# Reordering of the value projection, pool mixing and first output-projection slice around the recurrent core, with new filler amounts and one scratch tile moved to another tag

A Trainium2 kernel in Tile, reviewed for correctness before it was run.

## The reference

~~~python
import jax, jax.numpy as jnp
from jax import lax
import numpy as np
D_MODEL = 2048
BATCH = 1
SEQ = 256
DEPTH = 1
MIX_WIDTH = D_MODEL
POOL_WIDTH = MIX_WIDTH // 2
RWKV_WIDTH = MIX_WIDTH - POOL_WIDTH
POOL_WINDOWS = (2, 4, 8, 16)
N_POOL_GROUPS = len(POOL_WINDOWS)
POOL_GROUP = POOL_WIDTH // N_POOL_GROUPS
HEAD_SIZE = 64
N_RWKV_HEADS = RWKV_WIDTH // HEAD_SIZE
D_DECAY_LORA = 64
D_AAA_LORA = 64
D_MV_LORA = 32
D_GATE_LORA = 160
D_FF = 4 * D_MODEL
D_PLE = 256
NORM_EPS = 1e-6
GN_EPS = 64e-5
SHIFT_WIDTH = 3 * RWKV_WIDTH + D_DECAY_LORA + D_AAA_LORA + D_GATE_LORA
IN_WIDTH = POOL_WIDTH + SHIFT_WIDTH
kernel_name = "hymba_pool_rwkv7_hybrid"
def rms_norm(x, g):
    xf = x.astype(jnp.float32)
    y = xf * lax.rsqrt(jnp.mean(xf * xf, axis=-1, keepdims=True) + NORM_EPS)
    return (y * g.astype(jnp.float32)).astype(x.dtype)
def token_shift(z, mu):
    zf = z.astype(jnp.float32)
    z_prev = jnp.pad(zf, ((0, 0), (1, 0), (0, 0)))[:, :-1]
    return zf + (z_prev - zf) * mu.astype(jnp.float32)
def causal_multiscale_pool(u):
    B, T, _ = u.shape
    uf = u.astype(jnp.float32).reshape(B, T, N_POOL_GROUPS, POOL_GROUP)
    cs = jnp.cumsum(uf, axis=1)
    t = jnp.arange(T)
    outs = []
    for gi, win in enumerate(POOL_WINDOWS):
        c = cs[:, :, gi]
        lagged = jnp.pad(c, ((0, 0), (win, 0), (0, 0)))[:, :T]
        cnt = jnp.minimum(t + 1, win).astype(jnp.float32)[None, :, None]
        outs.append((c - lagged) / cnt - uf[:, :, gi])
    return jnp.stack(outs, axis=2)
def wkv7_scan(r, decay, k, v, a_vec, b_vec):
    B, T, H, N = r.shape
    xs = tuple(jnp.swapaxes(z, 0, 1) for z in (r, decay, k, v, a_vec, b_vec))
    def step(S, inp):
        r_t, w_t, k_t, v_t, a_t, b_t = inp
        sa = jnp.einsum('bhij,bhj->bhi', S, a_t)
        S = S * w_t[:, :, None, :] + sa[..., None] * b_t[:, :, None, :] + v_t[..., None] * k_t[:, :, None, :]
        y = jnp.einsum('bhij,bhj->bhi', S, r_t)
        return S, y
    S0 = jnp.zeros((B, H, N, N), jnp.float32)
    _, y = lax.scan(step, S0, xs)
    return jnp.swapaxes(y, 0, 1)
def rwkv7_time_mix(zr, zk, zv, zw, za, zg, zvr, v_first, w0, w_up, a0, a_up, g_up,
                   v0, v_up, k_k, k_a, r_k, gn_g, gn_b):
    f32 = jnp.float32
    B, T, _ = zr.shape
    H, N = N_RWKV_HEADS, HEAD_SIZE
    r = zr
    k = zk
    v = zv
    w = -jax.nn.softplus(-(w0.astype(f32) + jnp.tanh(zw) @ w_up.astype(f32))) - 0.5
    decay = jnp.exp(-jnp.exp(w))
    a = jax.nn.sigmoid(a0.astype(f32) + za @ a_up.astype(f32))
    g = jax.nn.sigmoid(zg) @ g_up.astype(f32)
    if zvr is None:
        v_first = v
    else:
        v = v + (v_first - v) * jax.nn.sigmoid(v0.astype(f32) + zvr @ v_up.astype(f32))
    hs = lambda z: z.reshape(B, T, H, N)
    kk = hs(k * k_k.astype(f32))
    kk = kk / jnp.maximum(jnp.linalg.norm(kk, axis=-1, keepdims=True), 1e-12)
    k = k * (1.0 + (a - 1.0) * k_a.astype(f32))
    r_h, k_h, v_h, a_h = hs(r), hs(k), hs(v), hs(a)
    y = wkv7_scan(r_h, hs(decay), k_h, v_h, -kk, kk * a_h)
    mu = jnp.mean(y, axis=-1, keepdims=True)
    var = jnp.mean(jnp.square(y - mu), axis=-1, keepdims=True)
    y = (y - mu) * lax.rsqrt(var + GN_EPS) * gn_g.astype(f32).reshape(H, N) + gn_b.astype(f32).reshape(H, N)
    y = y + jnp.sum(r_h * k_h * r_k.astype(f32), axis=-1, keepdims=True) * v_h
    return y.reshape(B, T, RWKV_WIDTH) * g, v_first
def setup_inputs(seed: int = 0) -> dict:
    key = jax.random.key(seed)
    ks = iter(jax.random.split(key, 40))
    f32 = jnp.float32
    def nrm(shape, scale):
        return jax.random.normal(next(ks), shape, f32) * scale
    def unif(shape, lo, hi):
        return jax.random.uniform(next(ks), shape, f32, minval=lo, maxval=hi)
    L, Lm1, D, R = DEPTH, DEPTH - 1, D_MODEL, RWKV_WIDTH
    return {
        "x": nrm((BATCH, SEQ, D), 1.0),
        "p": nrm((DEPTH, BATCH, SEQ, D_PLE), 1.0),
        "attn_norm": 1.0 + nrm((L, D), 0.02),
        "w_in": nrm((L, D, IN_WIDTH), D ** -0.5),
        "mu_shift": unif((L, SHIFT_WIDTH), 0.0, 1.0),
        "w_vres_dn": nrm((Lm1, D, D_MV_LORA), D ** -0.5),
        "mu_vres": unif((Lm1, D_MV_LORA), 0.0, 1.0),
        "v0": nrm((Lm1, R), 0.5),
        "v_up": nrm((Lm1, D_MV_LORA, R), D_MV_LORA ** -0.5),
        "pool_w": nrm((L, N_POOL_GROUPS, POOL_GROUP, POOL_GROUP), POOL_GROUP ** -0.5),
        "pool_scale": 0.5 + nrm((L, POOL_WIDTH), 0.1),
        "w0": unif((L, R), -4.0, 1.0),
        "w_up": nrm((L, D_DECAY_LORA, R), D_DECAY_LORA ** -0.5),
        "a0": nrm((L, R), 0.3),
        "a_up": nrm((L, D_AAA_LORA, R), D_AAA_LORA ** -0.5),
        "g_up": nrm((L, D_GATE_LORA, R), D_GATE_LORA ** -0.5),
        "k_k": 0.85 + nrm((L, R), 0.05),
        "k_a": 1.0 + nrm((L, R), 0.05),
        "r_k": nrm((L, N_RWKV_HEADS, HEAD_SIZE), 0.1),
        "gn_g": 1.0 + nrm((L, R), 0.02),
        "gn_b": nrm((L, R), 0.02),
        "w_out": nrm((L, MIX_WIDTH, D), MIX_WIDTH ** -0.5),
        "mlp_norm": 1.0 + nrm((L, D), 0.02),
        "w_ffn_up": nrm((L, D, D_FF), D ** -0.5),
        "w_ffn_down": nrm((L, D_FF, D), D_FF ** -0.5),
        "ple_norm": 1.0 + nrm((L, D), 0.02),
        "w_ple_gate": nrm((L, D, D), D ** -0.5),
        "w_ple_proj": nrm((L, D_PLE, D), D_PLE ** -0.5),
        "final_norm": 1.0 + nrm((D,), 0.02),
    }
def reference(x, p, attn_norm, w_in, mu_shift, w_vres_dn, mu_vres, v0, v_up, pool_w, pool_scale,
              w0, w_up, a0, a_up, g_up, k_k, k_a, r_k, gn_g, gn_b, w_out, mlp_norm, w_ffn_up,
              w_ffn_down, ple_norm, w_ple_gate, w_ple_proj, final_norm):
    B, T, _ = x.shape
    R = RWKV_WIDTH
    o_w = 3 * R
    o_a = o_w + D_DECAY_LORA
    o_g = o_a + D_AAA_LORA
    v_first = None
    for i in range(DEPTH):
        h = rms_norm(x, attn_norm[i])
        if i == 0:
            z = h @ w_in[0]
        else:
            z = h @ jnp.concatenate([w_in[i], w_vres_dn[i - 1]], axis=1)
        z_pool = z[..., :POOL_WIDTH]
        zs = token_shift(z[..., POOL_WIDTH:IN_WIDTH], mu_shift[i])
        zvr = None if i == 0 else token_shift(z[..., IN_WIDTH:], mu_vres[i - 1])
        d = causal_multiscale_pool(z_pool)
        pool_out = jnp.einsum('btgc,gcd->btgd', d, pool_w[i].astype(jnp.float32)).reshape(B, T, POOL_WIDTH)
        pool_out = pool_out * pool_scale[i].astype(jnp.float32)
        rwkv_out, v_first = rwkv7_time_mix(
            zs[..., :R], zs[..., R:2 * R], zs[..., 2 * R:o_w], zs[..., o_w:o_a], zs[..., o_a:o_g], zs[..., o_g:],
            zvr, v_first, w0[i], w_up[i], a0[i], a_up[i], g_up[i],
            None if i == 0 else v0[i - 1], None if i == 0 else v_up[i - 1],
            k_k[i], k_a[i], r_k[i], gn_g[i], gn_b[i])
        mix = jnp.concatenate([pool_out, rwkv_out], axis=-1).astype(x.dtype)
        x = x + mix @ w_out[i]
        h2 = rms_norm(x, mlp_norm[i])
        x = x + jnp.square(jax.nn.relu(h2 @ w_ffn_up[i])) @ w_ffn_down[i]
        gate = jax.nn.sigmoid(rms_norm(x, ple_norm[i]) @ w_ple_gate[i])
        x = x + gate * (p[i] @ w_ple_proj[i])
    return rms_norm(x, final_norm)
_drawn_inputs = setup_inputs
def setup_inputs(seed=0):
    import zlib
    import numpy as np
    out = dict(_drawn_inputs(seed))
    spreads = {}
    factors = {'attn_norm': 3.654,
     'k_k': 47.686,
     'k_a': 2.773,
     'gn_g': 155.484,
     'gn_b': 165.842,
     'mlp_norm': 10.407,
     'ple_norm': 200.0,
     'final_norm': 20.332,
     'p': 8.0,
     'pool_scale': 6.216,
     'w_ple_gate': 8.0,
     'w_ple_proj': 8.0}
    for name, (base, spread) in spreads.items():
        noise = np.random.default_rng([zlib.crc32(name.encode()), seed]).standard_normal(out[name].shape)
        drawn = base * np.exp(spread * noise) if base else spread * noise
        out[name] = __import__('jax').numpy.asarray(drawn.astype(out[name].dtype))
    for name, factor in factors.items():
        out[name] = (out[name] * factor).astype(out[name].dtype)
    return out
~~~

## The kernel before

This version passed the check below.

Parts that the change does not touch are left out, as marked.

~~~python
import math
from contextlib import ExitStack
import concourse.bass as bass
import concourse.tile as tile
from concourse import mybir
from concourse._compat import with_exitstack
from concourse.masks import make_block_diagonal, make_identity, make_upper_triangular
F32 = mybir.dt.float32
F32R = mybir.dt.float32r
AF = mybir.ActivationFunctionType
ALU = mybir.AluOpType
AX = mybir.AxisListType
PSUM = bass.MemoryType.PSUM
T = 256
D = 2048
NK = D // 128
FF = 8192
NORM_EPS = 1e-6
GN_EPS = 64e-5
WDEC = math.exp(-0.5)
WINDOWS = (2, 4, 8, 16)
NSPLIT = 2
PARAM_COLS = {}
# ... lines 24 to 32 left out
NPAR = _o
# ... lines 34 to 53 left out
):
    nc = tc.nc
    const = ctx.enter_context(tc.tile_pool(name="const", bufs=1))
    wp = ctx.enter_context(tc.tile_pool(name="wp", bufs=3))
    act = ctx.enter_context(tc.tile_pool(name="act", bufs=1))
    psm = ctx.enter_context(tc.tile_pool(name="psm", bufs=3, space=PSUM))
    rctx = ctx.enter_context(ExitStack())
    psr = rctx.enter_context(tc.tile_pool(name="psr", bufs=5, space=PSUM))
    mc = rctx.enter_context(tc.tile_pool(name="mc", bufs=1))
    more = []
    def mm_bank(name):
        if more:
            turns["mm"] += 1
            if turns["mm"] % 4 == 0:
                return more[0].tile([128, 512], F32, tag="mmx", name=name)
        return psm.tile([128, 512], F32, tag="mm", name=name)
    def rw_bank(name):
        return psr.tile([128, 512], F32, tag="rw", name=name)
    par_sb = const.tile([128, NPAR], F32, name="par_sb")
# ... lines 73 to 76 left out
    eps_n = const.tile([128, 1], F32, name="eps_n")
    warm = const.tile([128, 1], F32, name="warm")
# ... lines 79 to 81 left out
    eps_g = const.tile([128, 1], F32, name="eps_g")
    nc.vector.memset(eps_g, GN_EPS)
    ident = const.tile([128, 128], F32, name="ident")
    make_identity(nc, ident)
    ones = const.tile([128, 128], F32, name="ones")
    nc.vector.memset(ones, 1.0)
    cmask = mc.tile([128, 128], F32, name="cmask")
    rmask = mc.tile([128, T], F32, name="rmask")
    states = [mc.tile([128, 2, 4, 64], F32, name=f"state{i}") for i in range(2)]
    make_block_diagonal(nc, cmask, 64)
    cen = mc.tile([128, 128], F32, name="cen")
    nc.vector.scalar_tensor_tensor(cen, cmask, -1.0 / 64.0, ident, op0=ALU.mult, op1=ALU.add)
    jsel = mc.tile([128, 46], F32, name="jsel")
# ... lines 95 to 99 left out
    cmask1 = mc.tile([128, 128], F32, name="cmask1")
# ... lines 101 to 104 left out
    edge = mc.tile([128, 4, 16], F32, name="edge")
# ... lines 106 to 109 left out
    def make_bands():
        wband = mc.tile([128, 4, 272], F32, tag="wband", name="wband")
# ... lines 112 to 121 left out
    omu = mc.tile([128, m1 - m0], F32, name="omu")
    nc.vector.tensor_scalar(omu, par_sb[:, m0:m1], -1.0, 1.0, op0=ALU.mult, op1=ALU.add)
    oka = mc.tile([128, 8], F32, name="oka")
# ... lines 125 to 128 left out
    def ring(tag, dt, name):
        if extra:
            turns[tag] += 1
            if turns[tag] % 4 == 0:
                return extra[0].tile([128, 1024], dt, tag=f"{tag}x", name=name)
        return wp.tile([128, 1024], dt, tag=tag, name=name)
# ... lines 135 to 162 left out
    def gemm_cols(src, acts, name, consume, hooks=()):
# ... lines 164 to 184 left out
        consume(banks)
    def gemm_toks(src, acts, name, consume, kps=None, hooks=(), banks=None, begin=True, end=True):
        banks = [mm_bank(f"{name}_b{i}") for i in range(2)] if banks is None else banks
        kps = list(range(src.shape[0])) if kps is None else kps
# ... lines 189 to 214 left out
    def advance():
# ... lines 216 to 219 left out
        except StopIteration:
            queue.pop(0)
            return 0.0
    def fill(us):
        while us > 0 and queue:
            us -= advance()
    def finish(gen):
        while any(g is gen for g in queue):
            advance()
    def queued(gen):
        queue.append(gen)
        return gen
    def run(gen):
        for _ in gen:
            pass
    def a8(slot, name, dt=F32):
        return act.tile([128, 2048], dt, tag=f"a{slot}", name=name)
    def rms_stat(srcs, name):
        s4 = const.tile([128, 2, 2], F32, tag="s4", bufs=2, name=f"s4_{name}")
        for tt in range(2):
            for hf in range(2):
                junk = fp.tile([128, 1024], F32, tag="t", bufs=2, name=f"junk_{name}{tt}{hf}")
# ... lines 242 to 244 left out
        ss = const.tile([128, 2], F32, tag="ss", bufs=2, name=f"ss_{name}")
        nc.vector.tensor_tensor(ss, s4[:, :, 0], s4[:, :, 1], op=ALU.add)
        return ss
    def rms_inv(ss, name):
        rs = const.tile([128, 2], F32, tag="rs", bufs=2, name=f"rs_{name}")
# ... lines 250 to 257 left out
    rp = rctx.enter_context(tc.tile_pool(name="rp", bufs=1))
    def e4(tag):
        return rp.tile([128, 4, T], F32, tag=tag, name=f"{tag}_t")
    hsel = mc.tile([128, 128], F32, name="hsel")
# ... lines 262 to 264 left out
    qmask = mc.tile([128, 8, 32], F32, name="qmask")
# ... lines 266 to 282 left out
    xq = [rp.tile([128, 2, 4, T], F32, tag="AR", bufs=2, name=f"xq{i}") for i in range(2)]
# ... lines 284 to 289 left out
    def squares(q):
        xr_ = xq[q // 2][:, q % 2]
        sq = rp.tile([128, 4, T], F32, tag=f"q{q}", name=f"sqx{q}")
# ... lines 293 to 296 left out
    def load_wag(tag, k0, n, eng=nc.sync):
        wr = rp.tile([128, n, 288], F32, tag=tag, name=f"wag{k0}")
# ... lines 299 to 335 left out
    rs1 = const.tile([128, 2], F32, tag="rs", bufs=2, name="rs_n1")
    with tc.high_priority(30000):
        nc.scalar.activation(rs1, sbank[:, 0:2], AF.Sqrt, bias=eps_n, scale=1.0 / D)
        nc.vector.reciprocal(rs1, rs1)
        s_bc = mc.tile([128, 4, 272], F32, tag="wband", name="s_bc")[:, 0, 0:T]
        s_ps = rw_bank("s_ps")[:, 0:T]
        dgs = rp.tile([128, 2, 128], F32, tag="gu", name="dgs")
# ... lines 343 to 364 left out
    zf = mc.tile([128, 3, T], F32, name="zf")
    zwa, zg, zg2 = zf[:, 0], zf[:, 1], zf[0:64, 2]
    def wag_out():
        wagS = rp.tile([128, 576], F32, tag="SC", bufs=2, name="wagS")
# ... lines 369 to 384 left out
        nc.scalar.activation(zf[32:64, 2, :], zf[0:32, 2, :], AF.Copy)
    def z_product(i, tag, mu_name, gi, hooks=()):
        box = []
        def consume(banks):
# ... lines 389 to 393 left out
            box.append(dst)
        return box, queued(gemm_cols(w_in[i + gi], hT, f"{tag}{gi}", consume, hooks))
    def pair_tile(tag, name, **kw):
        t_ = rp.tile([128, 2, 512], F32R, tag=tag, name=name, **kw)
# ... lines 398 to 414 left out
    def prod3(o, lh, ll, rh, rl, first=True, last=True):
        nc.tensor.matmul(o, lh, rh, start=first, stop=False, skip_group_check=True)
        nc.tensor.matmul(o, lh, rl, start=False, stop=False, skip_group_check=True)
        nc.tensor.matmul(o, ll, rh, start=False, stop=last, skip_group_check=True)
    ybuf = a8(1, "ybuf")
    def yb(gi, i):
        if gi == 0:
            return ybuf[:, i * 1024 : (i + 1) * 1024].rearrange("p (a t) -> p a t", a=4)
        return e4(("tF", "tB")[i])
    LO, HI = slice(0, 64), slice(64, 128)
    u_rows, v_rows = (LO, HI), (HI, LO)
    a_slot, r_slot = (0, 1), (1, 0)
    pcs = rp.tile([128, 2, 4, 4], F32, tag="pc", name="pcs")
    def rwkv_lora(gi):
        raw = rp.tile([128, 512], F32, tag="tF", name=f"wa{gi}")
        nc.sync.dma_start(raw, wa_up[:, gi * 512 : (gi + 1) * 512])
        st = {}
        sg, aa = e4("tA"), e4("tD")
        for half in range(2):
            if half:
                fill(0.7)
            bw, ba = rw_bank("lw"), rw_bank("la")
            for bk, r in ((bw, slice(0, 64)), (ba, slice(64, 128))):
# ... lines 438 to 447 left out
        P, EI = e4("tA"), e4("tC")
# ... lines 449 to 454 left out
    def rwkv_k(gi, st, zk):
        P, EI, aa = st["P"], st["EI"], st["aa"]
        sq, kkn, k2 = e4("tF"), e4("tB"), e4("tE")
        with tc.high_priority(30000):
            for p in range(4):
                nc.scalar.activation(sq[:, p, :], zk[:, p, :], AF.Square, scale=col("k_k", 4 * gi + p))
        nc.scalar.activation(warm, sq[:, 3, 0:1], AF.Sqrt)
        fill(6.4)
        nb = head_sums(sq, "kkn", 8)
        rn = rp.tile([128, 32], F32, tag="rn", name=f"rn{gi}")
        rnq = rp.tile([128, T], F32, tag="sq", name=f"rnq{gi}")
        with tc.high_priority(30000):
# ... lines 467 to 471 left out
            )
        fill(4.6)
        rnb = head_spread(rnq, "rnb")
        for p in range(4):
# ... lines 476 to 484 left out
        AR = rp.tile([128, 4, 4, 2, 64], F32, tag="AR", bufs=2, name=f"AR{gi}")
        BK = rp.tile([128, 4, 4, 2, 64], F32, tag="BK", name=f"BK{gi}")
# ... lines 487 to 513 left out
    def rwkv_scores(gi, st, cs=(0, 1, 2, 3)):
        AR, BK = st["AR"], st["BK"]
        if 0 in cs:
            st["SC"] = rp.tile([128, 2, 4, 8, 64], F32, tag="SC", bufs=2, name=f"SC{gi}")
        SC = st["SC"]
        cm = (cmask, cmask1)[gi].rearrange("s (k t) -> s k t", k=2)
        for c in cs:
            if c:
                fill(2.6)
            bks = [rw_bank(f"sc{e}") for e in range(2)]
            for p in range(4):
# ... lines 525 to 537 left out
    def rwkv_sources(gi, st):
        BK, pc = st["BK"], st["pc"]
        for c in range(3):
            for p in range(4):
                bkc = BK[:, p, c].rearrange("p i t -> p (i t)")
                nc.scalar.activation(bkc, bkc, AF.Copy, scale=pc[:, p, c : c + 1])
        fill(5.0)
        if gi:
            q2, q3 = (rp.tile([128, n, 4, 128], F32, tag=tg, name=f"BKt1{tg}") for tg, n in (("q2", 2), ("q3", 1)))
            BKt = [q2[:, 0], q2[:, 1], q3[:, 0]]
        else:
            b3 = rp.tile([128, 3, 4, 128], F32, tag="BKt", name="BKt0")
# ... lines 550 to 558 left out
    def inverse(sts):
        AT, X, tmp = (
            rp.tile([128, 32, 32], F32, tag=tg, name=nm) for nm, tg in (("AT", "tB"), ("X", "tD"), ("tmp", "tE"))
# ... lines 562 to 582 left out
        T1G = rp.tile([128, 32, 32], F32, tag="tB", name="T1G")
# ... lines 584 to 595 left out
    def rwkv_merge(sts):
        T1G = sts[0]["T1G"]
        pairs = [(solved(gi, st), slice(gi * 64, gi * 64 + 32), slice(gi * 64 + 32, gi * 64 + 64)) for gi, st in enumerate(sts)]
        for hf in range(2):
# ... lines 600 to 604 left out
            for a_, top, low in pairs:
                nc.scalar.activation(T1G[low, hf * 16 : hf * 16 + 16].rearrange("t u j -> t (u j)"), b[low, :], AF.Copy)
        fill(2.6)
        for hf in range(2):
            b = rw_bank("qm")
            for u in range(16):
                uu = hf * 16 + u
                for a_, top, low in pairs:
                    nc.tensor.matmul(b[top, u * 32 : u * 32 + 32], T1G[low, uu, :], a_[low, uu, 32:64], start=True, stop=True)
            for a_, top, low in pairs:
                nc.scalar.activation(
                    a_[top, hf * 16 : hf * 16 + 16, 32:64], b[top, :].rearrange("j (u t) -> j u t", t=32), AF.Copy
                )
    def bonus_sums(gi, st):
        nb = head_sums(st["rk"], "bsum", 1)
        st["bs"] = rp.tile([128, T], F32, tag="sq", name=f"bs{gi}")
        with tc.high_priority(30000):
            nc.scalar.activation(st["bs"], nb, AF.Copy)
    def bonus(st, zv):
        bon = st["rk"]
        for p, b in enumerate(head_spread(st["bs"], "bon")):
            with tc.high_priority(30000):
                nc.vector.tensor_tensor(bon[:, p, :], b, zv[:, p, :], op=ALU.mult)
    def rwkv_values(gi, st, zv):
        bonus(st, zv)
        if gi:
            uv = a8(0, "UV1").rearrange("s (c h i) -> s c h i", c=4, h=8)
            UV = [uv[:, c] for c in range(4)]
        else:
            uvs = [rp.tile([128, 2, 8, 64], F32, tag=f"q{i}", name=f"UV0_{i}") for i in range(2)]
            UV = [uvs[c // 2][:, c % 2] for c in range(4)]
        for tt in range(2):
            b = rw_bank("vt")
            for p in range(4):
                nc.tensor.matmul(b[:, p * 128 : (p + 1) * 128], zv[:, p, tt * 128 : (tt + 1) * 128], cen, start=True, stop=True)
            for i in range(2):
                nc.scalar.activation(flat3(UV[2 * tt + i])[v_rows[gi]], b[i * 64 : (i + 1) * 64, :], AF.Copy)
        st["UV"] = UV
    def rwkv_core(sts):
        Rs = rp.tile([128, 2, 8, 64], F32, tag="tD", name="R")
        yss = [rp.tile([128, 2, 8, 64], F32, tag=tg, name=f"ys{gi}") for gi, tg in enumerate(("tE", "zv"))]
        SCs, UVs, ARs, BKts = ([st[k] for st in sts] for k in ("SC", "UV", "AR", "BKt"))
        def half(b, rows, part):
            return b[rows, part * 256 : part * 256 + 256]
        def direct(bs, c, p):
            for e in range(2):
                for gi in range(2):
                    h = 2 * p + e
                    nc.tensor.matmul(
                        half(bs[e], u_rows[gi], 0)[:, p * 64 : p * 64 + 64],
                        SCs[gi][v_rows[gi], a_slot[gi], c, h, :], UVs[gi][c][v_rows[gi], h, :],
                        start=p == 0, stop=c == 0, skip_group_check=True,
                    )
        def through_state(c, cur, bs, part):
            for p in range(4):
                for gi, e in ((0, 0), (1, 1), (1, 0), (0, 1)):
                    r = slice(e * 64, e * 64 + 64)
                    nc.tensor.matmul(
                        half(bs[e], (u_rows, v_rows)[part][gi], part)[:, p * 64 : p * 64 + 64],
                        ARs[gi][r, p, c, (a_slot, r_slot)[part][gi], :], cur[r, gi, p, :],
                        start=False, stop=False, skip_group_check=True,
                    )
        def by_parity(t_):
            return t_.rearrange("s (p e) i -> s e p i", e=2)
        def quarter(b):
            return b.rearrange("s (p i) -> s p i", i=64)
        bs = [rw_bank(f"dy{e}") for e in range(2)]
        for p in range(4):
            direct(bs, 0, p)
        norms = []
        for c in range(4):
            cur, nxt = states[c % 2], states[(c + 1) % 2]
            if c > 0:
                through_state(c, cur, bs, 0)
            R = Rs[:, c % 2]
            with tc.high_priority(30000):
                for e in range(2):
                    nc.scalar.activation(by_parity(R)[:, e], quarter(half(bs[e], slice(0, 128), 0)), AF.Copy)
                if 0 < c < 3:
                    nc.vector.tensor_tensor(nxt, cur, pcs[:, :, :, c : c + 1].to_broadcast([128, 2, 4, 64]), op=ALU.mult)
            if c > 0:
                through_state(c, cur, bs, 1)
            fill(1.5)
            us = rw_bank("us")
            bn = [rw_bank(f"dy{e}") for e in range(2)] if c < 3 else None
            for h in range(8):
                for gi in range(2):
                    nc.tensor.matmul(
                        us[u_rows[gi], h * 64 : h * 64 + 64], SCs[gi][u_rows[gi], a_slot[gi], c, h, :], R[u_rows[gi], h, :],
                        start=True, stop=True,
                    )
                if c < 3 and h % 2:
                    direct(bn, c + 1, h // 2)
            with tc.high_priority(30000):
                nc.scalar.activation(flat3(UVs[0][c])[LO], us[LO, :], AF.Copy)
                nc.vector.tensor_copy(flat3(UVs[1][c])[HI], us[HI, :])
            fill(1.5)
            if c < 3:
                for gi in range(2):
                    for h in range(8):
                        e, p = h % 2, h // 2
                        o = gi * 256 + p * 64
                        nc.tensor.matmul(
                            us[e * 64 : e * 64 + 64, o : o + 64], BKts[gi][c][:, p, e * 64 : e * 64 + 64], UVs[gi][c][:, h, :],
                            start=True, stop=True,
                        )
                add = us.rearrange("j (g p i) -> j g p i", g=2, i=64)
                with tc.high_priority(30000):
                    if c == 0:
                        nc.scalar.activation(nxt, add, AF.Copy)
                    else:
                        nc.vector.tensor_tensor(nxt, nxt, add, op=ALU.add)
            for h in range(8):
                p, e = h // 2, h % 2
                for gi in range(2):
                    nc.tensor.matmul(
                        half(bs[e], v_rows[gi], 1)[:, p * 64 : p * 64 + 64], SCs[gi][:, r_slot[gi], c, h, :], UVs[gi][c][:, h, :],
                        start=False, stop=True, skip_group_check=True,
                    )
            for gi in range(2):
                rows = slice(c % 2 * 64, c % 2 * 64 + 64)
                for e in range(2):
                    nc.scalar.activation(by_parity(yss[gi][rows, c // 2])[:, e], quarter(half(bs[e], v_rows[gi], 1)), AF.Copy)
            bs = bn
            if c < 3:
                fill(1.8)
            if c % 2:
                norms.append([group_norm(gi, c // 2, yss[gi][:, c // 2]) for gi in range(2)])
        return norms
    def flat3(t_):
        return t_.rearrange("s h i -> s (h i)")
    def group_norm(gi, tt, ysb):
        with tc.high_priority(25000):
            vs = rp.tile([128, 8], F32, tag="gv", bufs=2, name=f"gv{gi}{tt}")
            sq = rp.tile([128, 8, 64], F32, tag="sq", name=f"sqy{gi}{tt}")
            nc.scalar.activation(sq, ysb, AF.Square)
            nc.vector.tensor_reduce(vs, sq, axis=AX.X, op=ALU.add)
            nc.scalar.activation(vs, vs, AF.Sqrt, bias=eps_g, scale=1.0 / 64.0)
            nc.vector.reciprocal(vs, vs)
# ... lines 744 to 754 left out
    def gate_load(gi):
        raw = rp.tile([128, 768], F32, tag="gu", name=f"gu{gi}")
        nc.sync.dma_start(raw[:, 0:512], g_up[0:128, gi * 512 : (gi + 1) * 512])
        for half in range(2):
            c0 = gi * 512 + half * 256
            nc.sync.dma_start(raw[half * 32 : half * 32 + 32, 512:768], g_up[128:160, c0 : c0 + 256])
        return raw
    def rwkv_gates(raw):
        banks = [rw_bank("gt") for half in range(2)]
        for p in range(4):
            o = banks[p // 2][:, p % 2 * T : (p % 2 + 1) * T]
            nc.tensor.matmul(o, raw[:, p * 128 : (p + 1) * 128], zg, start=p % 2 == 0, stop=False, skip_group_check=True)
        for j in range(2):
            for half in range(2):
                r = slice(half * 32, half * 32 + 32)
                nc.tensor.matmul(
                    banks[half][:, j * T : (j + 1) * T], raw[r, 512 + j * 128 : 640 + j * 128], zg2[r],
                    start=False, stop=True, skip_group_check=True,
                )
        return banks
# ... lines 775 to 781 left out
    def pool_in(i, banks):
        zt = rp.tile([128, 2, 512], F32, tag="zr" if i else "zk", name=f"zt{i}")
# ... lines 784 to 786 left out
        return zt
    def pool_chunk(i, zt):
        ds_ = []
        for wi in range(2):
            g = 2 * i + wi
            bank = rw_bank(f"pd{g}")
            for ct in range(2):
                c = slice(wi * 256 + ct * 128, wi * 256 + ct * 128 + 128)
                nc.tensor.matmul(
                    bank[:, ct * T : ct * T + 144], zt[:, 0, c], wband[:, g, 0:144],
                    start=ct == 0, stop=False, skip_group_check=True,
                )
                nc.tensor.matmul(
                    bank[:, ct * T + 128 : ct * T + T], zt[:, 1, c], wband[:, g, 144:272],
                    start=False, stop=True, skip_group_check=True,
                )
            dh, dl = pair_tile((("tA", "tC"), ("q0", "q1"))[i][wi], f"d{g}")
            split_sb(dh, dl, bank)
            ds_.append([t_.rearrange("p (a t) -> p a t", a=2) for t_ in (dh, dl)])
        return ds_
    def pool_weights(i):
        praw = load_raw(pool_w[i].rearrange("p w k n -> p (w k n)"), 1024, f"pw{i}")
        t_ = rp.tile([128, 2, 2, 512], F32R, tag=("BK", "AR")[i], bufs=1 + i, name=f"pws{i}")
        for wi in range(2):
            split_sb(t_[:, wi, 0], t_[:, wi, 1], praw[:, wi * 512 : (wi + 1) * 512])
        return [(t_[:, wi, 0], t_[:, wi, 1]) for wi in range(2)]
    def pool_mix(i, ds_, pws):
        mp = a8((2, 5)[i], f"mp{i}", F32R)
        with tc.high_priority(30000):
            for wi in range(2):
                wh, wl = pws[wi]
                g = 2 * i + wi
                dh, dl = ds_[wi]
# ... lines 820 to 822 left out
                for ct in range(2):
                    j = 2 * wi + ct
                    src = bank[:, ct * T : (ct + 1) * T]
                    h_ap = mp[:, j * T : (j + 1) * T]
                    nc.scalar.activation(h_ap, src, AF.Copy, scale=col("pool_scale", 2 * g + ct))
                    nc.vector.scalar_tensor_tensor(
                        mp[:, 1024 + j * T : 1024 + (j + 1) * T], src, col("pool_scale", 2 * g + ct), h_ap.bitcast(F32),
                        op0=ALU.mult, op1=ALU.subtract,
                    )
        return mp
    zk0, p_zk0 = z_product(4, "zk", "mu_k", 0)
    zr0, p_zr0 = z_product(2, "zr", "mu_r", 0)
    zv0, p_zv0 = z_product(6, "zv", "mu_v", 0)
    zk1, p_zk1 = z_product(4, "zk", "mu_k", 1)
    zr1, p_zr1 = z_product(2, "zr", "mu_r", 1)
    zv1, p_zv1 = z_product(6, "zv", "mu_v", 1)
    pool, mixes, xr = [], [], []
    p_zp0 = queued(gemm_toks(w_in[0], hT, "zp0", lambda banks: pool.append(pool_in(0, banks))))
    p_zp1 = queued(gemm_toks(w_in[1], hT, "zp1", lambda banks: pool.append(pool_in(1, banks))))
    def mix(k):
        m, j = mixes[k // 4], k % 4
        return m[:, j * T : (j + 1) * T], m[:, 1024 + j * T : 1024 + (j + 1) * T]
    def residual(banks, n):
        for tt in range(2):
            xs = xr[tt][:, n * 512 : (n + 1) * 512]
            with tc.high_priority(30000):
                nc.vector.tensor_tensor(xs, banks[tt], xs, op=ALU.add)
    fill(3.0)
    wag_out()
    fill(14.0)
    st0 = rwkv_lora(0)
    finish(p_zk0)
    wband = make_bands()
    rwkv_k(0, st0, zk0[0])
    finish(p_zr0)
    rwkv_r(0, st0, zr0[0])
    fill(7.0)
    rwkv_scores(0, st0)
    rwkv_sources(0, st0)
    bonus_sums(0, st0)
    finish(p_zv0)
    fill(4.0)
    st1 = rwkv_lora(1)
    rwkv_values(0, st0, zv0[0])
    finish(p_zk1)
    rwkv_k(1, st1, zk1[0])
    finish(p_zr1)
    rwkv_r(1, st1, zr1[0])
    fill(7.0)
    rwkv_scores(1, st1)
    sts = (st0, st1)
    beside += [inverse(sts), 1.0, 0.0]
    rwkv_sources(1, st1)
    bonus_sums(1, st1)
    finish(p_zv1)
    gu = gate_load(0)
    fill(4.0)
    rwkv_values(1, st1, zv1[0])
    while beside:
        fill(1.0)
    rwkv_merge(sts)
    fill(3.0)
    norms = rwkv_core(sts)
    finish(p_zp1)
    xr.extend(a8(3 + tt, f"x{tt}") for tt in range(2))
    for tt in range(2):
        nc.sync.dma_start(xr[tt], x[tt * 128 : (tt + 1) * 128, :])
    YTs = [yb(gi, 1) for gi in range(2)]
    pws = [pool_weights(i) for i in range(2)]
    ds0 = pool_chunk(0, pool[0])
    for gi in range(2):
        group_out(gi, 0, norms[0][gi], YTs[gi])
    ds1 = pool_chunk(1, pool[1])
    mixes.append(pool_mix(0, ds0, pws[0]))
    o0 = [mm_bank(f"o0_b{i}") for i in range(2)]
    p_o0 = [queued(gemm_toks(w_out[0], mix, "o0", None, kps, (), o0, kps[0] == 0, False)) for kps in ((0, 1), (2, 3))]
    fill(1.4)
    for gi in range(2):
        group_out(gi, 1, norms[1][gi], YTs[gi])
    mixes.append(pool_mix(1, ds1, pws[1]))
    mgs = []
    for gi in range(2):
        banks = rwkv_gates(gu)
        if gi == 0:
            gu = gate_load(1)
        mgs.append(a8(gi, f"mg{gi}", F32R))
        rwkv_out(YTs[gi], sts[gi]["rk"], banks, mgs[gi])
        fill(3.0)
    finish(p_o0[0])
    finish(p_o0[1])
    mixes += mgs
    order.close()
    rctx.close()
    fp = ctx.enter_context(tc.tile_pool(name="fp", bufs=1))
    extra.append(fp)
    more.append(ctx.enter_context(tc.tile_pool(name="psx", bufs=1, space=PSUM)))
    psw = ctx.enter_context(tc.tile_pool(name="psw", bufs=2, space=PSUM))
    def wide_bank(name):
        return psw.tile([128, 2, 512], F32, tag="wide", name=name)
    def gemm_wide(src, acts, name, consume):
        for half in range(2):
            bank = wide_bank(f"{name}_w{half}")
            for kq in range(4):
                raw = load_raw(src[half, kq].rearrange("p a n -> p (a n)"), 1024, f"{name}{half}_{kq}")
                for a, (wh, wl) in enumerate(split_w(raw, f"{name}{half}_{kq}")):
                    for b in range(2):
                        k = kq * 4 + 2 * a + b
                        hl = acts(k)
                        for ct in range(2):
                            c = slice(b * 256 + ct * 128, b * 256 + ct * 128 + 128)
                            nc.tensor.matmul(
                                bank[:, ct, :].rearrange("p (s t) -> p s t", s=2), wh[:, c], hl,
                                start=k == 0, stop=False, skip_group_check=True,
                            )
                            nc.tensor.matmul(
                                bank[:, ct, 0:T], wl[:, c], hl[:, 0, :], start=False, stop=k == 15, skip_group_check=True
                            )
            consume(half, bank)
    def transposed(name):
        hl = fp.tile([128, 2, NK, T], F32R, tag="h2", name=name)
        h, l = hl[:, 0], hl[:, 1]
        def part(norm, n):
            for j2 in range(2 * n, 2 * n + 2):
                if j2 % 2 == 0:
                    b = wide_bank(f"{name}t")
                for jj in range(2):
                    j = 2 * j2 + jj
                    for tt in range(2):
                        nc.tensor.transpose(
                            b[:, j2 % 2, jj * T + tt * 128 : jj * T + (tt + 1) * 128], xr[tt][:, j * 128 : (j + 1) * 128], ident
                        )
                for jj in range(2):
                    j = 2 * j2 + jj
                    src = b[:, j2 % 2, jj * T : (jj + 1) * T]
                    nc.scalar.activation(h[:, j, :], src, AF.Copy, scale=col(norm, j))
                    nc.vector.scalar_tensor_tensor(
                        l[:, j, :], src, col(norm, j), h[:, j, :].bitcast(F32), op0=ALU.mult, op1=ALU.subtract
                    )
        return part, lambda k: hl[:, :, k, :]
    h2_part, h2 = transposed("h2")
    for n in range(4):
        done = lambda banks: residual(banks, n)
        if n == 0:
            run(gemm_toks(w_out[n], mix, f"o{n}", done, (4, 5, 6, 7), (), o0, False))
        else:
            run(gemm_toks(w_out[n], mix, f"o{n}", done))
        h2_part("mlp_norm", n)
    s2 = const.tile([128, 2], F32, name="s2sq")
    def inv_ms():
        ss2 = rms_stat(xr, "n2")
        nc.vector.tensor_scalar(s2, ss2, 1.0 / D, NORM_EPS, op0=ALU.mult, op1=ALU.add)
        nc.vector.reciprocal(s2, s2)
    kept = []
    keep_at = ["yd"] * 5 + ["a5", "ys", "th"]
    def keep():
        kp = len(kept)
        where = keep_at[kp]
        raw = load_raw(w_gate[3, kp].rearrange("p a n -> p (a n)"), 1024, f"gk{kp}")
        if where == "a5":
            w = a8(5, f"gk{kp}", F32R)
            wh, wl = w[:, 0:1024], w[:, 1024:2048]
        else:
            bufs = {"yd": 10, "ys": 2, "th": 2}[where]
            wh, wl = (fp.tile([128, 1024], F32R, tag=where, bufs=bufs, name=f"gk{kp}{c}") for c in "hl")
        for a in range(2):
            nc.scalar.activation(wh[:, a * 512 : (a + 1) * 512], raw[:, a * 512 : (a + 1) * 512], AF.Copy)
        nc.vector.tensor_tensor(wl, raw, wh.bitcast(F32), op=ALU.subtract)
        kept.append([(wh[:, c : c + 512], wl[:, c : c + 512]) for c in (0, 512)])
    SEVEN = (2, 4, 7, 9, 11, 13)
    F_A11, F_A12, F_A22, F_S1, F_S3, F_S2, F_S4 = range(7)
    def mm(o, l, r, first, last):
        nc.tensor.matmul(o, l, r, start=first, stop=last, skip_group_check=True)
    def mm3(o, a, w, first, last):
        (a_h, a_l), (w_h, w_l) = a, w
        mm(o, a_h, w_h, first, False)
        mm(o, a_h, w_l, False, False)
        mm(o, a_l, w_h, False, last)
    def square_plain(src, pr):
        d = fp.tile([128, 1024], F32R, tag="yd", bufs=10, name=f"yd{pr}")
# ... lines 1002 to 1006 left out
    def square_seven(src, pr, q):
        if q < 4:
            y = a8((0, 1, 2, 5)[q], f"ys{pr}", F32R)[:, 0:1792]
        else:
            y = fp.tile([128, 1792], F32R, tag="ys", bufs=2, name=f"ys{pr}")
        yh, yl = (y[:, c : c + 896].rearrange("p (f t) -> p f t", t=128) for c in (0, 896))
        k1t0, k1t1, k2t0, k2t1 = (src[:, c * 128 : (c + 1) * 128] for c in range(4))
        sf = fp.tile([128, 4, 128], F32, tag="u", bufs=3, name=f"sf{pr}")
# ... lines 1015 to 1021 left out
        split_sb(yh[:, 3:7], yl[:, 3:7], sf)
        return lambda f: (yh[:, f], yl[:, f])
    def weights_seven(ra, rb, name):
        b11, b21, b12, b22 = ra[:, 0:512], ra[:, 512:1024], rb[:, 0:512], rb[:, 512:1024]
        t = [fp.tile([128, 1024], F32, tag="t", bufs=2, name=f"t{i}_{name}") for i in range(2)]
        th = [fp.tile([128, 1024], F32R, tag="th", bufs=2, name=f"th{i}_{name}") for i in range(2)]
        tl = [fp.tile([128, 1024], F32R, tag="tl", bufs=2, name=f"tl{i}_{name}") for i in range(2)]
# ... lines 1029 to 1050 left out
    def sweep(src, acts, np_, name, residual_, hooks=()):
        hooks = dict(hooks)
        p2, p3, p4, d22 = (mm_bank(f"{name}_{q}") for q in ("p2", "p3", "p4", "d22"))
        w1, w2 = wide_bank(f"{name}_w1"), wide_bank(f"{name}_w2")
        p1, p6, p5, p7 = w1[:, 0], w1[:, 1], w2[:, 0], w2[:, 1]
# ... lines 1056 to 1062 left out
        for i in range(npair):
# ... lines 1064 to 1066 left out
            if i in SEVEN:
# ... lines 1068 to 1070 left out
                for which, o, f, t, last in (
                    ("p1", p1, F_A11, "b11", fin), ("p2", p2, F_A12, "b21", False), ("p3", p3, F_S4, "b22", False),
                    ("p5", p5, F_S1, "t1", fin), ("p7", p7, F_S3, "t3", fin), ("p6", p6, F_S2, "t2", fin),
                    ("p4", p4, F_A22, "t4", False),
                ):
                    put(which, o, a(f), w[t], last)
                if fin:
                    u = [fp.tile([128, 512], F32, tag="u", bufs=3, name=f"u{c}_{name}") for c in range(3)]
# ... lines 1079 to 1086 left out
                    residual_(n1, 1, u[2])
            else:
                ws = [split_w(r, f"{name}_{n}_{i}") for n, r in ((n0, ra), (n1, rb))]
                end = i == npair - 1
# ... lines 1091 to 1095 left out
    def scaled_residual(n, tt, src):
        xs = xr[tt][:, n * 512 : (n + 1) * 512]
        with tc.high_priority(30000):
            nc.vector.scalar_tensor_tensor(xs, src, s2[:, tt : tt + 1], xs, op0=ALU.mult, op1=ALU.add)
    def ffn_half(hf):
        acts = []
        for i in range(8):
            f = hf * 8 + i
            def square(bi, bank):
                r = fp.tile([128, 512], F32, tag="r", bufs=2, name=f"r{f}_{bi}")
# ... lines 1106 to 1110 left out
                if pr in SEVEN:
                    acts.append(square_seven(r, f"{hf}_{pr}", SEVEN.index(pr)))
                else:
                    acts.append(square_plain(r, f"{hf}_{pr}"))
            gemm_wide(w_up[f], h2, f"u{f}", square)
            if f == 1:
# ... lines 1117 to 1123 left out
    ph, pl = (fp.tile([128, 512], F32R, tag="u", bufs=3, name=nm) for nm in ("ph", "pl"))
    split_sb(ph, pl, praw[:, 0:512])
    pp = [a8(1 + tt, f"pp{tt}") for tt in range(2)]
    for n in range(4):
        def copy_out(banks):
            for tt in range(2):
                nc.scalar.activation(pp[tt][:, n * 512 : (n + 1) * 512], banks[tt], AF.Copy)
        run(gemm_toks(w_proj[n], lambda k: (ph[:, k * T : (k + 1) * T], pl[:, k * T : (k + 1) * T]), f"pp{n}", copy_out))
        h3_part("ple_norm", n)
    fn = a8(0, "fn")
    nc.sync.dma_start(fn, fnorm.partition_broadcast(128))
    rs3 = rms_inv(rms_stat(xr, "n3"), "n3")
    ss4 = const.tile([128, 2, 5], F32, name="ss4")
    nc.vector.memset(ss4, NORM_EPS)
    pre = const.tile([128, 2], F32, name="pre")
    msq = const.tile([128, 2], F32, name="msq")
    def gated(tt, n0, n, slot, src, last=False):
        ns = slice(n0, n0 + n)
        g_ = fp.tile([128, 512], F32, tag="r", bufs=2, name=f"gate{n0}{tt}")
# ... lines 1143 to 1146 left out
        nc.vector.tensor_tensor(pr, gt, pp[tt][:, ns], op=ALU.mult)
        nc.vector.tensor_tensor(xr[tt][:, ns], xr[tt][:, ns], pr, op=ALU.add)
        if last:
            nc.vector.tensor_tensor_reduce(
                pr, xr[tt][:, ns], xr[tt][:, ns], 1.0 / D, pre[:, tt : tt + 1], op0=ALU.mult, op1=ALU.add,
                accum_out=msq[:, tt : tt + 1],
            )
            return
        nc.scalar.activation(pr, xr[tt][:, ns], AF.Square, scale=D**-0.5, accum_out=ss4[:, tt, slot : slot + 1])
        if n0 + n == (1536, 1792)[tt]:
            nc.vector.tensor_reduce(pre[:, tt : tt + 1], ss4[:, tt], axis=AX.X, op=ALU.add)
        nc.vector.tensor_tensor(xr[tt][:, ns], xr[tt][:, ns], fn[:, ns], op=ALU.mult)
    def gated_both(n):
        return lambda banks: [gated(tt, n * 512, 512, n, banks[tt]) for tt in range(2)]
    for n in range(3):
        run(gemm_toks(w_gate[n], h3, f"gt{n}", gated_both(n), None, {kp: keep for kp in ((1, 3, 5) if n < 2 else (1, 3))}))
    def kept_product(tt, c0, n, name):
        bank = mm_bank(name)
        o, ts_ = bank[:, 0:n], slice(tt * 128, (tt + 1) * 128)
        for k in range(NK):
            hl = h3(k)
            a_h, a_l = hl[:, 0, ts_], hl[:, 1, ts_]
            wh, wl = (w[:, c0 : c0 + n] for w in kept[k // 2][k % 2])
            nc.tensor.matmul(o, a_h, wh, start=k == 0, stop=False)
            nc.tensor.matmul(o, a_h, wl, start=False, stop=False)
            nc.tensor.matmul(o, a_l, wh, start=False, stop=k == NK - 1)
        return o
    def final(tt, cut):
        sc = const.tile([128, 1], F32, name=f"rsf{tt}")
        nc.scalar.activation(sc, msq[:, tt : tt + 1], AF.Sqrt)
        nc.vector.reciprocal(sc, sc)
        row = out[tt * 128 : (tt + 1) * 128]
        x_ = xr[tt]
        for c0, c1, eng in ((0, 256, 0), (768, 1280, 1), (256, 768, 0), (1280, cut, 1), (cut, 2048, 1)):
            x_c = x_[:, c0:c1]
            if c0 == cut:
                nc.vector.scalar_tensor_tensor(x_c, x_c, sc, fn[:, cut:2048], op0=ALU.mult, op1=ALU.mult)
            elif eng:
                nc.vector.tensor_scalar_mul(x_c, x_c, sc)
            else:
                nc.scalar.activation(x_c, x_c, AF.Copy, scale=sc)
            nc.sync.dma_start(row[:, c0:c1], x_c)
    gated(0, 1536, 512, 0, kept_product(0, 0, 512, "gt3a"), last=True)
    final(0, 1536)
# ... lines 1191 to 1238 left out
def kernel(**inputs):
# ... lines 1240 to 1246 left out
    for name, v in _layout(inputs).items():
        v = _np.ascontiguousarray(v)
        arrays[f"in_{name}_dram"] = v
        args.append(nc.dram_tensor(f"in_{name}_dram", v.shape, _mybir.dt.from_np(v.dtype), kind="ExternalInput").ap())
    args.append(nc.dram_tensor("out_0_dram", (T, D), _mybir.dt.float32, kind="ExternalOutput").ap())
# ... lines 1252 to 1256 left out
~~~

## The change

The change keeps the tensor engine busier around the serial RWKV core. The value products `zv0` and `zv1` are queued after the key and receptance products, so more GEMM work remains beside the triangular inverse, and the core's `fill` amounts grow to absorb the pool projections. The second pool projection is spread over the core. The first output slice `o0` is then accumulated inside the same phase, RWKV rows first and pool rows last, with its residual added there. The bonus sums move to tag `gu`, because the first group's sums now outlive the second group's norm scratch in `sq`.

~~~diff
--- before.py
+++ after.py
@@ -616,9 +616,9 @@
                     a_[top, hf * 16 : hf * 16 + 16, 32:64], b[top, :].rearrange("j (u t) -> j u t", t=32), AF.Copy
                 )
     def bonus_sums(gi, st):
         nb = head_sums(st["rk"], "bsum", 1)
-        st["bs"] = rp.tile([128, T], F32, tag="sq", name=f"bs{gi}")
+        st["bs"] = rp.tile([128, T], F32, tag="gu", name=f"bs{gi}")
         with tc.high_priority(30000):
             nc.scalar.activation(st["bs"], nb, AF.Copy)
     def bonus(st, zv):
         bon = st["rk"]
@@ -683,9 +683,9 @@
                 if 0 < c < 3:
                     nc.vector.tensor_tensor(nxt, cur, pcs[:, :, :, c : c + 1].to_broadcast([128, 2, 4, 64]), op=ALU.mult)
             if c > 0:
                 through_state(c, cur, bs, 1)
-            fill(1.5)
+            fill(2.4)
             us = rw_bank("us")
             bn = [rw_bank(f"dy{e}") for e in range(2)] if c < 3 else None
             for h in range(8):
                 for gi in range(2):
@@ -697,9 +697,9 @@
                     direct(bn, c + 1, h // 2)
             with tc.high_priority(30000):
                 nc.scalar.activation(flat3(UVs[0][c])[LO], us[LO, :], AF.Copy)
                 nc.vector.tensor_copy(flat3(UVs[1][c])[HI], us[HI, :])
-            fill(1.5)
+            fill(2.4)
             if c < 3:
                 for gi in range(2):
                     for h in range(8):
                         e, p = h % 2, h // 2
@@ -726,9 +726,9 @@
                 for e in range(2):
                     nc.scalar.activation(by_parity(yss[gi][rows, c // 2])[:, e], quarter(half(bs[e], v_rows[gi], 1)), AF.Copy)
             bs = bn
             if c < 3:
-                fill(1.8)
+                fill(2.4)
             if c % 2:
                 norms.append([group_norm(gi, c // 2, yss[gi][:, c // 2]) for gi in range(2)])
         return norms
     def flat3(t_):
@@ -831,11 +831,11 @@
                     )
         return mp
     zk0, p_zk0 = z_product(4, "zk", "mu_k", 0)
     zr0, p_zr0 = z_product(2, "zr", "mu_r", 0)
-    zv0, p_zv0 = z_product(6, "zv", "mu_v", 0)
     zk1, p_zk1 = z_product(4, "zk", "mu_k", 1)
     zr1, p_zr1 = z_product(2, "zr", "mu_r", 1)
+    zv0, p_zv0 = z_product(6, "zv", "mu_v", 0)
     zv1, p_zv1 = z_product(6, "zv", "mu_v", 1)
     pool, mixes, xr = [], [], []
     p_zp0 = queued(gemm_toks(w_in[0], hT, "zp0", lambda banks: pool.append(pool_in(0, banks))))
     p_zp1 = queued(gemm_toks(w_in[1], hT, "zp1", lambda banks: pool.append(pool_in(1, banks))))
@@ -859,12 +859,9 @@
     fill(7.0)
     rwkv_scores(0, st0)
     rwkv_sources(0, st0)
     bonus_sums(0, st0)
-    finish(p_zv0)
-    fill(4.0)
     st1 = rwkv_lora(1)
-    rwkv_values(0, st0, zv0[0])
     finish(p_zk1)
     rwkv_k(1, st1, zk1[0])
     finish(p_zr1)
     rwkv_r(1, st1, zr1[0])
@@ -872,46 +869,52 @@
     rwkv_scores(1, st1)
     sts = (st0, st1)
     beside += [inverse(sts), 1.0, 0.0]
     rwkv_sources(1, st1)
+    finish(p_zv0)
+    fill(4.0)
+    rwkv_values(0, st0, zv0[0])
     bonus_sums(1, st1)
     finish(p_zv1)
-    gu = gate_load(0)
     fill(4.0)
     rwkv_values(1, st1, zv1[0])
+    gu = gate_load(0)
     while beside:
         fill(1.0)
     rwkv_merge(sts)
     fill(3.0)
     norms = rwkv_core(sts)
-    finish(p_zp1)
-    xr.extend(a8(3 + tt, f"x{tt}") for tt in range(2))
-    for tt in range(2):
-        nc.sync.dma_start(xr[tt], x[tt * 128 : (tt + 1) * 128, :])
     YTs = [yb(gi, 1) for gi in range(2)]
-    pws = [pool_weights(i) for i in range(2)]
+    pws = [pool_weights(0)]
     ds0 = pool_chunk(0, pool[0])
     for gi in range(2):
         group_out(gi, 0, norms[0][gi], YTs[gi])
-    ds1 = pool_chunk(1, pool[1])
-    mixes.append(pool_mix(0, ds0, pws[0]))
-    o0 = [mm_bank(f"o0_b{i}") for i in range(2)]
-    p_o0 = [queued(gemm_toks(w_out[0], mix, "o0", None, kps, (), o0, kps[0] == 0, False)) for kps in ((0, 1), (2, 3))]
-    fill(1.4)
+    fill(4.0)
     for gi in range(2):
         group_out(gi, 1, norms[1][gi], YTs[gi])
-    mixes.append(pool_mix(1, ds1, pws[1]))
     mgs = []
     for gi in range(2):
         banks = rwkv_gates(gu)
         if gi == 0:
             gu = gate_load(1)
         mgs.append(a8(gi, f"mg{gi}", F32R))
         rwkv_out(YTs[gi], sts[gi]["rk"], banks, mgs[gi])
         fill(3.0)
-    finish(p_o0[0])
-    finish(p_o0[1])
-    mixes += mgs
+    finish(p_zp1)
+    xr.extend(a8(3 + tt, f"x{tt}") for tt in range(2))
+    for tt in range(2):
+        nc.sync.dma_start(xr[tt], x[tt * 128 : (tt + 1) * 128, :])
+    mixes += [pool_mix(0, ds0, pws[0]), None] + mgs
+    o0 = [mm_bank(f"o0_b{i}") for i in range(2)]
+    def out0(*kps):
+        return gemm_toks(w_out[0], mix, "o0", lambda banks: residual(banks, 0), kps, (), o0, 4 in kps, 2 in kps)
+    run(out0(4, 5))
+    pws.append(pool_weights(1))
+    ds1 = pool_chunk(1, pool[1])
+    run(out0(6, 7))
+    mixes[1] = pool_mix(1, ds1, pws[1])
+    run(out0(0, 1))
+    run(out0(2, 3))
     order.close()
     rctx.close()
     fp = ctx.enter_context(tc.tile_pool(name="fp", bufs=1))
     extra.append(fp)
@@ -960,13 +963,10 @@
                     )
         return part, lambda k: hl[:, :, k, :]
     h2_part, h2 = transposed("h2")
     for n in range(4):
-        done = lambda banks: residual(banks, n)
-        if n == 0:
-            run(gemm_toks(w_out[n], mix, f"o{n}", done, (4, 5, 6, 7), (), o0, False))
-        else:
-            run(gemm_toks(w_out[n], mix, f"o{n}", done))
+        if n:
+            run(gemm_toks(w_out[n], mix, f"o{n}", lambda banks: residual(banks, n)))
         h2_part("mlp_norm", n)
     s2 = const.tile([128, 2], F32, name="s2sq")
     def inv_ms():
         ss2 = rms_stat(xr, "n2")
~~~

## The check

The check is the build for the chip, then a run in the instruction-level simulator with its race detector on. The run must end, and the outputs must be finite and agree with the reference within bounds. The ways it can end:

A. it passes
B. a data race: two accesses to the same memory (SBUF, PSUM or DRAM) that nothing orders, a PSUM bank conflict among them
C. a semaphore race: a wait that different increments can meet, or an increment or clear that is not ordered with a wait and can change what the wait sees
D. deadlock or hang: instructions wait on each other for ever, whether the build finds the cycle, the simulator stops, or the run times out
E. NaN or inf turns up in an output or on the way
F. wrong values: finite, but they differ from the reference by more than the check allows
G. a read of memory that was never written or still holds another tile's data, or an access out of bounds
H. the build refuses the kernel: no space, an operand or instruction that the hardware rules do not allow, or a check of the builder such as low-precision accumulation
I. the chip stops the program with an error

## The review, before the run

**Bonus sums in `gu` (one slot).** `bs0` is written in `bonus_sums(0, st0)` and last read by `head_spread(st["bs"], "bon")` in `rwkv_values(0, ...)`. That call now comes after `rwkv_k(1, ...)`, whose `rnq1` takes tag `sq`, so leaving `bs0` in `sq` would have held that slot across it. In `gu` the code order is `dgs`, `bs0`, `bs1`, gate 0, gate 1. `bonus_sums(1, st1)` follows `rwkv_values(0)`, and `gate_load(0)` was moved behind `rwkv_values(1)`. Each first write therefore follows the previous tile's last read. The unwritten corner of the gate tile (rows 64 to 127, columns 512 on) is never read.

**`zv` slot.** `zv0` is finished before `rwkv_values(0)`. `zv1` writes the slot only in its `consume`. A 2048x512 product here is 16 k x 4 x 3 matmuls of 256 columns, about 20 µs at one column per cycle. The `fill(4.0)` before `rwkv_values(0)` cannot complete it. `zk1` and `zr1` still follow the reads of `zk0` and `zr0`.

**`UV0` in `q0`/`q1`.** It now begins later, so its lifetime only shrinks. `BKt1` uses `q2`/`q3`, and `pool_chunk(1)` takes `q0`/`q1` after the core.

**`while beside: fill(1.0)`.** This would spin for ever on an empty queue. The queue now holds more work when `inverse` starts: `zv0`, `zv1`, `zp0`, `zp1`. Safe.

**`pool[0]` without `finish(p_zp0)`.** This is a Python index that only fills can satisfy. After `finish(p_zv1)` come 4.0, 2.6, 3.0 and, in the core, 3 x 7.2 + 4.8 = 26.4. That is at least 36 µs for a product of about 20 µs, and each `fill` rounds up to a whole step. `pool[0]` exists, and `finish(p_zp1)` still precedes `pool[1]`.

**Suspended `zp1`.** While suspended in the core, it holds two of three `mm` banks. The visible code there uses `rw_bank`. `load_raw` in `pool_weights(0)` uses the same three-slot weight ring. The generator's held tiles do not depend on the pool tile, so no cycle forms.

**`act` slots.** `xr` (a3, a4) and `mp` (a2, a5) are still first written after `finish(p_zp1)`, the last visible reader of `hT`. `mg0` (a0) follows the core's reads of `UV1`. `mg1` (a1) follows `rwkv_out(0)`, the last user of `ybuf`.

**`ds0` and `pws[0]`.** They live longer in `tA`, `tC` and `BK`, across `group_out` and `rwkv_out`. Those bodies are partly hidden.

**`o0` accumulation.** The batches run (4,5), (6,7), (0,1), (2,3), with `begin` on `4 in kps` and `end` on `2 in kps`. All eight pairs appear once. `mix(k)` finds `mixes[2]`, `[3]`, `[0]`, `[1]` filled in turn, and the `None` is replaced before (2,3).

By the Trainium skill's PSUM page, the first matmul issued in a bank and quadrant for accumulation must carry the flag that clears the written bits, unless the region was first set to 0 by a memset and no matmul carries the flag. If the hidden start test were `k == 0`, starting at k = 8 would not set it on the group's first matmul. The old call passed `begin=False` with `kps=(2, 3)`, where such a test would need no `begin`, so a position-relative test is far likelier.

`residual(banks, 0)` runs once, after the `xr` loads, and the later loop skips GEMM 0 but still runs `h2_part("mlp_norm", 0)`. Its transposes depend on the residual through `xr`.

**Numerics.** Only the summation order of `o0` changes.

Least trusted: the hidden start/stop logic of `gemm_toks` under the new `kps` order, then the implicit completion of `zp0`.

A 0.85, B 0.02, C 0.01, D 0.04, E 0.01, F 0.03, G 0.01, H 0.03, I 0.00

Forecast: A

## The result

The version passed the check. It also gave the right result on a Trainium2 chip.

## An earlier try

An earlier version of this change deadlocked:

~~~text
DeadlockException: Deadlock detected!
Tile gu1_3421 (needed by I-3422, InstDMACopy from kernel.py::757) is waiting for a slot of tag 'gu' of pool 'rp' (bufs=1); all of that tag's slots are held by gu0_2433.
Tile x1_3454 (needed by I-3456, InstDMACopy from kernel.py::905) is waiting for a slot of tag 'a4' of pool 'act' (bufs=1); all of that tag's slots are held by hTl0_157.
Tile x0_3453 (needed by I-3455, InstDMACopy from kernel.py::905) is waiting for a slot of tag 'a3' of pool 'act' (bufs=1); all of that tag's slots are held by hTh1_156.
Tile X_1981 (needed by I-1987, InstMemset from kernel.py::567) is waiting for a slot of tag 'tD' of pool 'rp' (bufs=1); all of that tag's slots are held by tD_t_1339.
Tile rnq1_1516 (needed by I-1520, InstTensorTensor from kernel.py::470) is waiting for a slot of tag 'sq' of pool 'rp' (bufs=1); all of that tag's slots are held by bs0_1334.
Tile wh_zr1_6_1659 (needed by I-1661, InstActivation from kernel.py::143) is waiting for a slot of tag 'wh' of pool 'wp' (bufs=3); all of that tag's slots are held by wh_zr1_3_1541, wh_zr1_4_1597, wh_zr1_5_1628.
[cut]
~~~

From that version to this one:

~~~diff
--- before.py
+++ after.py
@@ -611,19 +611,19 @@
                 uu = hf * 16 + u
                 for a_, top, low in pairs:
                     nc.tensor.matmul(b[top, u * 32 : u * 32 + 32], T1G[low, uu, :], a_[low, uu, 32:64], start=True, stop=True)
             for a_, top, low in pairs:
                 nc.scalar.activation(
                     a_[top, hf * 16 : hf * 16 + 16, 32:64], b[top, :].rearrange("j (u t) -> j u t", t=32), AF.Copy
                 )
     def bonus_sums(gi, st):
         nb = head_sums(st["rk"], "bsum", 1)
-        st["bs"] = rp.tile([128, T], F32, tag="sq", name=f"bs{gi}")
+        st["bs"] = rp.tile([128, T], F32, tag="gu", name=f"bs{gi}")
         with tc.high_priority(30000):
             nc.scalar.activation(st["bs"], nb, AF.Copy)
     def bonus(st, zv):
         bon = st["rk"]
         for p, b in enumerate(head_spread(st["bs"], "bon")):
             with tc.high_priority(30000):
                 nc.vector.tensor_tensor(bon[:, p, :], b, zv[:, p, :], op=ALU.mult)
     def rwkv_values(gi, st, zv):
         bonus(st, zv)
@@ -869,21 +869,21 @@
     rwkv_scores(1, st1)
     sts = (st0, st1)
     beside += [inverse(sts), 1.0, 0.0]
     rwkv_sources(1, st1)
     finish(p_zv0)
     fill(4.0)
     rwkv_values(0, st0, zv0[0])
     bonus_sums(1, st1)
     finish(p_zv1)
-    gu = gate_load(0)
     fill(4.0)
     rwkv_values(1, st1, zv1[0])
+    gu = gate_load(0)
     while beside:
         fill(1.0)
     rwkv_merge(sts)
     fill(3.0)
     norms = rwkv_core(sts)
     YTs = [yb(gi, 1) for gi in range(2)]
     pws = [pool_weights(0)]
     ds0 = pool_chunk(0, pool[0])
     for gi in range(2):
~~~

## Which parts matter

Each of these was run through the same check:

- the change without its part at lines 620 to 620 (from `st["bs"] = rp.tile([128, T], F32, tag="sq", name=f"bs{gi}")`) of the kernel before: deadlocked ("DeadlockException: Deadlock detected! / Tile gu1_3421 (needed by I-3422, InstDMACopy from kernel.py::757) is waiting for a slot of tag 'gu' of pool 'rp' (bufs=1); all of that tag's slots are held by gu0_2502. / Tile x1_3454 (needed by I-3456, InstDMACopy from kernel.py::905) is waiting for a slot of tag 'a4' of pool 'act' (bufs=1); all of that tag's slots are held by hTl0_157.")

## Why

**The `sq` slot decides the outcome.** `sq` has one slot.

- Holder: `bs0`, written in `bonus_sums(0, st0)`.
- Waiter: `rnq1`, written in `rwkv_k(1, st1, zk1[0])`. It comes later in code order.
- Last read of `bs0`: `head_spread(st["bs"], "bon")` inside `rwkv_values(0, st0, zv0[0])`.

In the kernel before, `rwkv_values(0, ...)` stood ahead of `rwkv_k(1, ...)`, so the slot was free in time. The reordering puts that read after `rnq1`'s first write. With `bs0` still in `sq`, `rnq1` waits for a slot that only a later instruction frees.

The earlier try shows this wait: "Tile rnq1_1516 ... is waiting for a slot of tag 'sq' of pool 'rp' (bufs=1); all of that tag's slots are held by bs0_1334." The change without its tag move also deadlocked, so moving the sums out of `sq` is needed. Its printed excerpt stops before any `sq` line, so the same wait there is inferred.

Why the late read could not simply run early is also inferred. If `head_spread` takes its banks from tag `rw`, the banks of `bon` come after those of `rnb`, and `rnb` needs `rnq1`. Its body is left out.

**The `gu`, `a3` and `a4` waits in the earlier try's message look like consequences.**

- `gu0` precedes `gu1` in code order. `gu1` waits for `rwkv_gates(gu)` to read `gu0`.
- `hTh1` and `hTl0` precede `x0` and `x1`, which wait for the last readers of `hT`.

All of these readers lie after the stuck `rnq1`. The first line of the message is therefore not the root.

**Why `gu` can take the sums.** In the printed lines the code order is `dgs`, `bs0`, `bs1`, `gu0`, `gu1`.

- `bs1` is written after `rwkv_values(0)`.
- `gate_load(0)` comes after `rwkv_values(1)`.
- `gate_load(1)` comes after the `rwkv_gates(gu)` that reads the first gate tile.

Each first write follows the previous tile's last read. The `gu` tag with `gate_load(0)` left in its old place was not run, so the need for that second move is not settled.

**`zv`.** `zv1` takes the slot when its product is consumed, and `rwkv_values(0)` reads `zv0` before `finish(p_zv1)`. Only `fill(4.0)` lies between `finish(p_zv0)` and that read, but the fills before `finish(p_zv0)` (7.0, 3 x 2.6 and 5.0 in the printed lines after `finish(p_zr1)`) may already have ended `zv0` and begun `zv1`. A fill long enough to finish `zv1` there would put the new write ahead of the old read, the same pattern as `sq` (not run).

**`pool[0]`.** No `finish(p_zp0)` exists. The printed fills between `finish(p_zv1)` and `pool_chunk(0, pool[0])` are 4.0 + 2.6 + 3.0 + 26.4 = 36, plus the `while beside` loop. The passing build shows that the entry existed when `pool_chunk(0, pool[0])` indexed it. Much smaller fills could make this an index error (not run).

**`o0` accumulation.** The batches run (4,5), (6,7), (0,1), (2,3), with begin at `4 in kps` and end at `2 in kps`. Keeping the old begin test, `kps[0] == 0`, would have started the group at the third batch. By the Trainium skill's PSUM page, a matmul that starts a group clears the written bits and overwrites its output, so the sums of the first two batches would be lost (not run).

The old calls passed `None` as consumer with end false, so the consumer was skipped there, but the printed lines do not show whether `None` or the end flag did that. The new calls pass the residual to every batch; the right values show that it was added once, so a batch without end skips its consumer.

**`mixes`.** The `None` is replaced before `out0(2, 3)`, the batch that reads it.

**Not settled.** No run isolates the new fill amounts or the new queue order.

## On a chip

The chip run gave the right result, so the rewritten `o0` group and the moved tiles hold there too. Nothing shown says whether the larger fills made the kernel faster, and nothing shown repeats the chip run.

## The review in hindsight

The forecast was right. The deciding step was the first paragraph: `rnq1` "takes tag `sq`, so leaving `bs0` in `sq` would have held that slot across it." The earlier try's message shows this wait, and the run without the tag move also deadlocked. The listed order `dgs`, `bs0`, `bs1`, gate 0, gate 1 then closed the new tag.

The review left the start and stop logic of `gemm_toks` as its least trusted place. The printed code does not close it. The old calls passed `None` as consumer with end false, so either could have been what skipped the consumer; the passing result settles that a batch without end does not consume.

The time estimates for `zv1` and `pool[0]` treat the amounts returned by `advance()` as tensor time, and most of that body is left out. The estimate for `zv1` also counts only `fill(4.0)`, though earlier fills may have begun `zv1`. The result agrees with the estimates but does not test their margin.

## What to carry to other kernels

When a reader moves later in the code, list every tile it reads, and for each one look for another tile of the same tag first written between the old place and the new one. With one slot that is a deadlock candidate, as `bs0` and `rnq1` in `sq` show. When a tile moves to another tag, write out that tag's full order of first writes and last reads. In a slot deadlock message, look for the pair whose holder is last read after the waiter's first write. The first line printed may be only a consequence.
